# A change to a kernel

A Trainium2 kernel in Tile. Each change is traced through the code before it is run; then its result is given, and at the end why.

## The inputs

From the reference program:

~~~python
D_MODEL = 1024
BATCH = 1
SEQ = 2048
DEPTH = 1
HEAD_DIM = 64
N_HEADS = D_MODEL // HEAD_DIM
N_SB_HEADS = N_HEADS // 2
N_CA_HEADS = N_HEADS - N_SB_HEADS
D_SB = N_SB_HEADS * HEAD_DIM
D_CA = N_CA_HEADS * HEAD_DIM
D_IN = 3 * D_SB + 3 * D_CA
D_FF = 4 * D_MODEL
CHUNK = 64
LEFT_CHUNKS = 8
BAND = (LEFT_CHUNKS + 1) * CHUNK
REL_CLIP = 128
N_REL = 2 * REL_CLIP + 1
Q_BLOCK = 128
EPS = 1e-6
NEG_INF = -1e30
kernel_name = "hybrid_stickbreak_chunkrel_adaln_encoder"
_drawn_inputs = setup_inputs
def setup_inputs(seed: int = 0) -> dict:
    key = jax.random.key(seed)
    ks = jax.random.split(key, 16)
    f32 = jnp.float32
    x = jax.random.normal(ks[0], (BATCH, SEQ, D_MODEL), f32)
    c = jax.random.normal(ks[1], (BATCH, D_MODEL), f32)
    g_norm1 = 1.0 + 0.01 * jax.random.normal(ks[2], (DEPTH, D_MODEL), f32)
    w_in = jax.random.normal(ks[3], (DEPTH, D_MODEL, D_IN), f32) * D_MODEL ** -0.5
    g_q = 1.0 + 0.01 * jax.random.normal(ks[4], (DEPTH, HEAD_DIM), f32)
    g_k = 1.0 + 0.01 * jax.random.normal(ks[5], (DEPTH, HEAD_DIM), f32)
    rel_bias = 0.1 * jax.random.normal(ks[6], (DEPTH, N_CA_HEADS, N_REL), f32)
    w_o = jax.random.normal(ks[7], (DEPTH, D_MODEL, D_MODEL), f32) * D_MODEL ** -0.5
    g_norm2 = 1.0 + 0.01 * jax.random.normal(ks[8], (DEPTH, D_MODEL), f32)
    w1 = jax.random.normal(ks[9], (DEPTH, D_MODEL, D_FF), f32) * D_MODEL ** -0.5
    w2 = jax.random.normal(ks[10], (DEPTH, D_FF, D_MODEL), f32) * D_FF ** -0.5
    w_ada = jax.random.normal(ks[11], (DEPTH, D_MODEL, 6 * D_MODEL), f32) * (0.5 * D_MODEL ** -0.5)
    b_ada = 0.01 * jax.random.normal(ks[12], (DEPTH, 6 * D_MODEL), f32)
    return {"x": x, "c": c, "g_norm1": g_norm1, "w_in": w_in, "g_q": g_q, "g_k": g_k,
            "rel_bias": rel_bias, "w_o": w_o, "g_norm2": g_norm2, "w1": w1, "w2": w2,
            "w_ada": w_ada, "b_ada": b_ada}
def setup_inputs(seed=0):
    import zlib
    import numpy as np
    out = dict(_drawn_inputs(seed))
    spreads = {}
    factors = {'g_norm1': 8.0, 'g_q': 8.0, 'g_k': 8.0, 'rel_bias': 8.0, 'g_norm2': 8.0, 'b_ada': 3.443}
    for name, (base, spread) in spreads.items():
        noise = np.random.default_rng([zlib.crc32(name.encode()), seed]).standard_normal(out[name].shape)
        drawn = base * np.exp(spread * noise) if base else spread * noise
        out[name] = __import__('jax').numpy.asarray(drawn.astype(out[name].dtype))
    for name, factor in factors.items():
        out[name] = (out[name] * factor).astype(out[name].dtype)
    return out
~~~

## The kernel

This version passes the check below. Parts that the changes do not touch are left out, as marked.

~~~python
from contextlib import ExitStack
from itertools import product
import concourse.bass as bass
import concourse.tile as tile
from concourse import mybir
from concourse.masks import make_identity
from concourse._compat import with_exitstack
F32 = mybir.dt.float32
F32R = mybir.dt.float32r
BF16 = mybir.dt.bfloat16
AF = mybir.ActivationFunctionType
ALU = mybir.AluOpType
# ... lines 13 to 21 left out
KT = D // P
# ... lines 23 to 37 left out
        pl, tag, bufs = self.homes.pop(0)
        self.homes.append((pl, tag, bufs))
        return pl.tile(shape, dtype, tag=tag, name=name, bufs=bufs)
class Later:
    def __init__(self):
        self.jobs = []
    def add(self, ticks, job):
        self.jobs.append([ticks, job])
    def tick(self):
        for j in self.jobs:
            j[0] -= 1
        now = [j for j in self.jobs if j[0] <= 0]
        self.jobs = [j for j in self.jobs if j[0] > 0]
        for j in now:
            j[1]()
    def flush(self):
        while self.jobs:
            self.jobs.pop(0)[1]()
@with_exitstack
def encoder_kernel(ctx, tc, xT, c, g1, g2, w_in, w_rest, gqk, bias, w_o, w1, w2, w_ada, b_ada, out):
    nc = tc.nc
    act, dve, pool, sp = nc.scalar, nc.vector, nc.gpsimd, nc.sync
# ... lines 60 to 63 left out
    dram = ctx.enter_context(tc.tile_pool(name="dram", bufs=1, space=DRAM))
# ... lines 65 to 75 left out
        return {i: dram.tile(shape, F32, name=name + "_".join(map(str, i))) for i in product(*map(range, counts))}
# ... lines 77 to 102 left out
    small = {t: [cols[:, 8 * (4 * i + j) : 8 * (4 * i + j) + 1] for j in range(4)] for i, t in enumerate(("m0", "m1", "l", "r"))}
# ... lines 104 to 106 left out
    later = Later()
# ... lines 108 to 152 left out
        pr = pp.tile([P, TB], F32, tag="ps", name=f"pr{tg}")
# ... lines 154 to 156 left out
    def norm_apply(which, x, k, dst, pl, tg):
        j = 3 * which * KT + k
        a, b = aff[:, which, k : k + 1], mod[:, j : j + 1]
        hi, lo = dst[k][:, 0, :], dst[k][:, 1, :]
# ... lines 161 to 167 left out
    def store_qk(kind, ca, ps, st, pair, tb, g=None):
        if g is None:
# ... lines 170 to 173 left out
        at = (ca, tb, pair)
        sp.dma_start(scr_k[at].rearrange("l d t -> d l t") if kind else scr_q[at], st.bitcast(F32))
# ... lines 176 to 179 left out
    def load_residual(g, n, pl):
        xr = temp(f"xr{g}_{n}") if drain else pl.tile([P, TB], F32, tag="xr", name=f"xr{g}_{n}")
# ... lines 182 to 186 left out
    if True:
# ... lines 188 to 216 left out
                raws[key, 0] = ring.tile([P, KT, CW], F32, tag="r8", name=f"wr{key[0]}_{p}")
                src = w_in[p]
            else:
                raws[key, m] = ring.tile([P, KT // 2, TB], F32, tag="r8", name=f"wr{key[0]}_{p}_{m}")
# ... lines 221 to 247 left out
        def pump():
            while coming and free[0]:
                weight_parts(*coming.pop(0))
        scales = []
        def scale_last():
            for x in scales:
                x[0] += 1
            while scales and scales[0][0] == 2:
# ... lines 256 to 258 left out
        def project(key, tb, ht, last):
# ... lines 260 to 280 left out
            for tt in range(4):
# ... lines 282 to 291 left out
                if kind == 2:
# ... lines 293 to 296 left out
                    for hf, sv in enumerate(svs):
# ... lines 298 to 322 left out
                if tt == 3:
# ... lines 324 to 328 left out
                    for n in range(4):
                        later.add(3 + n // 2, lambda n=n: turn(n))
                yield
        def prepare_wo(n):
            raw = stp.tile([P, KT, P], F32, tag="bg", name=f"wo{n}", bufs=2)
            sp.dma_start(raw, w_o[n])
            def rest():
                hi, lo = (stp.tile([P, KT, P], F32R, tag="st", name=f"wo{x}{n}") for x in "hl")
                split(hi, lo, raw)
                for l, w in enumerate((hi, lo)):
# ... lines 339 to 349 left out
        jobs = [(0, 3, 3), (0, 6, 3), (0, 6, 2), (2, 3, 2), (2, 2, 2), (0, 8, 3), (0, 8, 2), (2, 0, 2), (2, 1, 2)]
        jobs += [(0, p, t) for p in (4, 10) for t in (3, 2)]
        jobs += [(1, p, t) for p, t in ((6, 1), (6, 0), (8, 1), (8, 0), (4, 1))]
        keys = list(dict.fromkeys((f, p) for f, p, _ in jobs))
        loads = [(key, m) for key in keys for m in range(1 if key[1] < 4 else 2)]
        count = {key: 4 if key[1] < 4 else KT for key in keys}
        def load_raws(*q):
            while loads and len(raws) - sum(len(wts.get(k, ())) >= (4 if k[1] < 4 else 4 * m + 4) for k, m in raws) < 3:
                load_raw(*loads.pop(0), *q)
        def load_x(tb, q=None):
            xts[tb] = []
            for k in range(KT):
                xt = xp.tile([P, TB], F32, tag="xt", name=f"xt{tb}_{k}")
                (q or sp).dma_start(xt, xT[k * P : (k + 1) * P, tb * TB : (tb + 1) * TB])
                xts[tb].append(xt)
        def start_norm(tb, wait, more):
            tg = f"a{tb}"
            acc = norm_sums(np_, lambda k: xts[tb][k], tg)
            def second():
                dg = norm_rstd(np_, pq, acc, tg)
                def third():
                    r = norm_spread(pq, dg, tg)
                    for k, x in enumerate(xts[tb]):
# ... lines 373 to 396 left out
        load_x(3, osp)
# ... lines 398 to 404 left out
                wraw.append(ring.tile([P, 2, 3, CW], F32, tag="r8", name=f"wf{k}"))
# ... lines 406 to 456 left out
        for k in range(KT):
# ... lines 458 to 475 left out
            if k == KT - 3:
                load_raw(*loads.pop(0), osp)
                load_x(2, osp)
# ... lines 479 to 481 left out
            for m, p in enumerate(first):
# ... lines 483 to 490 left out
        sp = osp
        load_raws()
        for m, p in enumerate(first):
# ... lines 494 to 502 left out
        def hook(job, n):
            if (job, n) == ((0, 3, 3), 1):
# ... lines 505 to 508 left out
            if (job, n) == ((0, 6, 3), 2):
                norms.flush()
                end_norm(2, h_tile(2), 0, KT // 2)
            if (job, n) == ((0, 6, 3), 3):
                end_norm(2, hts[2], KT // 2, KT)
            if (job, n) == ((0, 6, 2), 1):
                load_x(1)
            if (job, n) == ((0, 4, 3), 0):
                start_norm(1, 5, 3)
            if (job, n) == ((0, 10, 2), 0):
                norms.flush()
                end_norm(1, h_tile(1))
                load_x(0)
                behind.add(2, lambda: start_norm(0, 3, 2))
            if (job, n) == ((1, 6, 1), 2):
                norms.flush()
                end_norm(0, h_tile(0), 0, KT // 2)
            if (job, n) == ((1, 6, 1), 3):
                end_norm(0, hts[0], KT // 2, KT)
            if (job, n) == ((1, 6, 0), 1):
                sp.dma_start(scr_h, whole[0].bitcast(F32))
        def run_job(n):
            nonlocal credit
            key, t = jobs[n][:2], jobs[n][2]
            last = n + 1 == len(jobs) or jobs[n + 1][:2] != key
            load_raws()
            if last and key != keys[-1]:
                after = keys[keys.index(key) + 1]
                coming.extend((after, m) for m in range(len(wts.get(after, ())), count[after]))
            bank = project(key, t, hts[t], last)
            for b in range(2 if key[1] < 4 else 4):
                hook(jobs[n], b)
# ... lines 541 to 543 left out
                later.tick()
                credit += (2.4 if key[0] else 1.65) if key[1] > 3 else 1.0 * key[0]
                while todo and credit > 0:
                    cost, job = todo.pop(0)
                    job()
# ... lines 549 to 552 left out
        for n in range(len(jobs) - 1):
            run_job(n)
        for _, job in todo:
            job()
# ... lines 557 to 561 left out
    if True:
# ... lines 563 to 568 left out
        sp = nc.sync
# ... lines 570 to 603 left out
            def add():
                pool.tensor_tensor(o[rows, :], o[rows, :], tmp[rows, :], op=ALU.add)
                if u.h % 2:
                    wait(6 if u.g == 3 else 2, lambda: keep(u, o))
            soon.append(add)
        def wait(steps, job):
            soon.append(job if steps == 1 else lambda: wait(steps - 1, job))
        def keep(u, o):
            os = op.tile([P, 2, TB], F32R, tag="os", name=f"os{u.nm}", bufs=1)
            split(os[:, 0, :], os[:, 1, :], o, pool)
            q = act if u is units[-1] else sp
# ... lines 615 to 650 left out
        class SB(Unit):
# ... lines 652 to 659 left out
            def load(self):
                if self.first:
                    pend["q"] = load_q(0, self.h, self.g)
                    pend["last"] = [None] * 4
                self.q = pend["q"]
                self.carry = pend["last"]
                self.k = self.shared("k", lambda: load_k(0, self.h, self.c, 1, f"{self.g}_{self.c}"))
            def load_values(self):
                self.v = self.shared("v", lambda: load_v(0, self.h, self.c, 1, f"{self.g}_{self.c}"))
            def shared(self, what, get):
                if self.g < 3:
                    pend[what] = get()
# ... lines 672 to 680 left out
            def soft1(self, qi):
# ... lines 682 to 690 left out
                op, begin = (ALU.max, masked[:, :n]) if self.diag else (ALU.add, zero.to_broadcast([P, n]))
                dve.tensor_tensor_scan(
                    pt[:, 1 : n + 1], z[:, :n], begin, 1.0 if self.diag else before, op0=ALU.mult, op1=op,
# ... lines 694 to 702 left out
        class CA(Unit):
# ... lines 704 to 710 left out
            def load(self):
                h, g, nk = self.h, self.g, self.nk
                self.q = load_q(1, h, g)
                if g == 3:
                    k, self.bt = pend["ca"]
                    self.k = k[:, TB:]
                    return
                self.k = load_k(1, h, g, nk // TB, f"{g}")
                self.bt = op.tile([P, WIN], F32, tag="bias", name=f"bias{h}_{g}", bufs=2)
                n = min(WIN, nk)
                sp.dma_start(self.bt[:, :n], scr_b[h,][:, :n])
                pend["ca"] = self.k, self.bt
# ... lines 723 to 785 left out
        class Filler:
            def __init__(self, make, *x):
                self.tiles, self.ws, self.loaders = [], [], []
                self.gen = make(self, *x)
                self.src = next(self.gen)
            def fetch(self, n):
                while len(self.tiles) < n:
                    pl = (hx2, hxp, hxp)[turn[0] % 3]
                    turn[0] += 1
                    for k in range(len(self.tiles), len(self.tiles) + KT // 2):
                        t = pl.tile([P, 2, TB], F32R, tag="hx", name=f"fx{turn[0]}_{k}")
                        sp.dma_start(t.bitcast(F32), self.src(k))
                        self.tiles.append(t)
            def ahead(self):
                if self.src:
                    self.fetch(KT // 2)
                self.load()
            def load(self):
                if self.loaders:
                    self.ws.append(self.loaders.pop(0)())
            def first(self):
                while self.loaders:
                    self.load()
                return self.ws
            def moving(self):
                if self.src:
                    self.fetch(KT)
                return self.tiles
        def fill_qkv(self, tb, ht, pieces):
            self.tiles = ht or []
            wide = [p for p in pieces if p in VALS]
            def narrow_load(piece, i):
                w = ring.tile([P, KT // 2, 2, CW], F32R, tag="r8", name=f"fw{tb}_{piece}_{i}")
# ... lines 819 to 822 left out
                    w = ring.tile([P, 2, 2, TB], F32R, tag="r8", name=f"fw{tb}_{piece}_{k}")
# ... lines 824 to 836 left out
            banks = [(n, j) for n, piece in enumerate(pieces) for j in range(4 if piece in wide else 2)]
            plan = {}
            for n, piece in enumerate(pieces[1:], 1):
                at, old = banks.index((n, 0)) - 1, pieces[n - 1]
                if piece not in wide:
                    times = [(at, 0), (at, 4 if old not in wide else 6 if old == wide[0] else 2)]
                elif old not in wide:
                    times = [(at - 3 + i, 2) for i in range(4)] + [(at, 0), (at, 4)]
                else:
                    times = [(at, 0), (at, 4), (at, 5), (at, 6), (at, 7), (at, 6)]
                for t, job in zip(times, loads(piece)):
                    plan.setdefault(t, []).append((n, job))
# ... lines 849 to 854 left out
            for at, (n, j) in enumerate(banks):
                piece, w = pieces[n], parts[n]
                last = at + 1 == len(banks) or not banks[at + 1][1]
# ... lines 858 to 860 left out
                for k in range(KT):
                    for m, job in plan.pop((at, k), ()):
                        parts[m].update(job())
                    if at + 1 == len(banks) and k in (0, 4):
                        yield "ahead"
                    for i, (a, b) in enumerate(((0, 0), (0, 1), (1, 0))):
# ... lines 867 to 872 left out
                def keep():
# ... lines 874 to 876 left out
                    else:
# ... lines 878 to 881 left out
                        for hf, sv in enumerate(svs):
# ... lines 883 to 892 left out
        def outproj(self, g):
            def load(n):
                w = ring.tile([P, 2, KT, P], F32R, tag="r8", name=f"ow{g}_{n}")
                sp.dma_start(w.bitcast(F32), scr_wo[n,])
                return w
            self.loaders = [lambda n=n: load(n) for n in range(2)]
# ... lines 899 to 903 left out
            for n in range(KT):
# ... lines 905 to 907 left out
                if n + 2 < KT:
                    ws.append(load(n + 2))
# ... lines 910 to 915 left out
                for k in range(KT):
                    for i, (l, m) in enumerate(((0, 0), (0, 1), (1, 0))):
# ... lines 918 to 922 left out
        def finish_row(g, n, ps, xr):
# ... lines 924 to 934 left out
            def add(sq):
                pool.tensor_tensor(rows[g], rows[g], sq, op=ALU.add)
                if n == KT - 1:
                    later.add(3, second)
            def second():
                pv = norm_columns(dense, rows[g], f"m{g}")
                def powers():
                    y = norm_powers(op, pv, f"m{g}")
                    later.add(2, lambda: spread(y))
                later.add(1, powers)
            def spread(y):
                dg = norm_diagonal(op, y, f"m{g}")
                later.add(2, lambda: third(dg))
            def third(dg):
# ... lines 949 to 951 left out
                later.add(1, lambda: dve.tensor_copy(rows[g], pr))
# ... lines 953 to 956 left out
        STEPS = 4
# ... lines 958 to 970 left out
        def fill(part, more=0):
# ... lines 972 to 975 left out
            while credit >= 1 and filler and not rest:
                got = next(filler[0].gen, None)
                if got is None:
# ... lines 979 to 990 left out
        def force(f):
# ... lines 992 to 994 left out
            return None if got is None else callable(got)
        def load(u):
            need = (10,) if u.ca else (2, 3, 0, 1) + ((4,) if u.g == 0 else ())
            if u.g < 2:
                while not all((p, u.g) in have for p in need):
                    for job in soon:
                        job()
                    soon.clear()
                    force(filler[0])
            u.load()
# ... lines 1005 to 1008 left out
        for u in units[:AHEAD]:
            load(u)
        for _ in range(2):
            filler[0].load()
        run_job(len(jobs) - 1)
        units[0].scores(0)
        later.flush()
# ... lines 1016 to 1031 left out
        steps = [(u, st) for u in units for st in range(STEPS)]
        turns = {STEPS * n: 4 if u.ca else 8 for n, u in enumerate(units) if n and u.ca != units[n - 1].ca}
        for i in range(len(steps) + LAG):
            if i % STEPS == 0:
                if i // STEPS + AHEAD < len(units):
                    load(units[i // STEPS + AHEAD])
# ... lines 1038 to 1040 left out
            front, fs = steps[i] if i < len(steps) else (None, 0)
            back, bs = steps[i - LAG] if i >= LAG else (None, 0)
# ... lines 1043 to 1045 left out
            if back is not None:
# ... lines 1047 to 1050 left out
            if front is not None:
                front.soft1(fs)
            while first:
# ... lines 1054 to 1057 left out
            if front is not None:
                front.soft2(fs)
            for job in done:
                job()
            while len(late) > AVLAG:
                value(*late.pop(0))
            if i + 1 < len(steps):
                u, st = steps[i + 1]
                u.scores(st)
            fill(front.weight if front else 0.6, turns.get(i, 0))
            later.tick()
        for u, j in late:
            value(u, j)
        while soon:
            soon.pop(0)()
        later.flush()
    sp = osp
    drain.append(True)
    ph.close()
    NP = DFF // P // 2
    HK = KT // 2
# ... lines 1079 to 1084 stand in the diff
    scr_t = {(i, pr): dram.tile([P, HP, CN], F32, name=f"scr_t{i}_{pr}") for i in DOUBLE for pr in (3, 5, 6, 7)}
    scr_hid = scratch("scr_hid", [P, 2, TB], 2, 8, NP // 2)
    scr_s = scratch("scr_s", [P, 2, TB], 7, NP // 2)
    pm = ctx.enter_context(ExitStack())
    if True:
        opp = pm.enter_context(tc.tile_pool(name="opp", bufs=8, side="right"))
        tp = pm.enter_context(tc.tile_pool(name="tp", bufs=7, side="right"))
        spare = pm.enter_context(tc.tile_pool(name="spare", bufs=1, side="right"))
        accp = pm.enter_context(tc.tile_pool(name="accp", bufs=12, side="right"))
        hop = {k: pm.enter_context(tc.tile_pool(name=f"hop{k}", bufs=1, side="right")) for k in range(2)}
        np2 = pm.enter_context(tc.tile_pool(name="np2", bufs=2, side="right"))
        pp = Banks(zb, zb, ab, db, zb, zb, ab, db)
        fresh, seeded = Banks(zb, zb, db), Banks(ab)
        def operand(src, nm, eng=None, dst=None):
            o = opp.tile([P, 2, TB], F32R, tag="op", name=f"op{nm}") if dst is None else dst
            split(o[:, 0, :], o[:, 1, :], src, eng)
            return o
# ... lines 1102 to 1104 left out
            return homes[-1].tile(shape, dtype, tag="r8", name=name)
        def column_sum(eng, out, a, b, op):
            eng.tensor_tensor(out, a, b, op=op)
            return out
        def temp(nm):
            return tp.tile([P, TB], F32, tag="t", name=f"t{nm}")
        def kept(nm):
            return accp.tile([P, TB], F32, tag="c", name=f"c{nm}")
        def bank(nm, banks=pp):
            return banks.tile([P, TB], F32, tag="ps", name=f"ps{nm}")
        steps, jobs = [], {}
        def at(n, job):
            jobs.setdefault(n, []).append(job)
        hops = {}
        def norm2(tb, step):
            acc = rp.tile([P, TB], F32, tag="r", name=f"r{tb}")
            xs = {}
            def load(k):
                xs[k] = temp(f"xn{tb}_{k}")
                sp.dma_start(xs[k], scr_x[tb, k])
            def add(k):
                x = xs.pop(k)
                act.activation(x if k else acc, x, AF.Square)
                if k:
                    dve.tensor_tensor(acc, acc, x, op=ALU.add)
            def second():
# ... lines 1131 to 1137 left out
                later.add(6, third)
            for k in range(KT):
                at(step + 3 * k, lambda k=k: load(k))
                at(step + 3 * k + 4, lambda k=k: add(k))
            at(step + 3 * KT + 4, lambda: later.add(3, second))
        def right_blocks(mb, k, home):
            y = {}
            tiles = [(nm, 2 * mb + tb, k + HK * kk) for nm, tb, kk in (("11", 1, 0), ("12", 0, 0), ("21", 1, 1), ("22", 0, 1))]
            def load():
                for nm, tb, kk in tiles:
                    y[nm] = home(f"y{mb}_{k}_{nm}")
                    sp.dma_start(y[nm], scr_x[tb, kk])
# ... lines 1150 to 1154 left out
            def less(nm, a, b):
                column_sum(dve, y[nm], y[a], y[b], ALU.subtract)
            def multiply():
                for nm, tb, kk in tiles:
                    dve.tensor_tensor(y[nm], y[nm], rows[tb], op=ALU.mult)
            def shift():
                for nm, tb, kk in tiles:
# ... lines 1162 to 1164 left out
            def scale():
                multiply()
                shift()
                begin()
            def begin():
# ... lines 1170 to 1174 left out
                low(3, "22")
                less("11", "12", "11")
                high(5, "11")
                low(2, "21")
                less("12", "22", "12")
                high(7, "12")
            def rest():
                low(5, "11")
                less("22", "22", "11")
                high(6, "22")
                low(7, "12")
                less("21", "21", "22")
                high(4, "21")
                low(6, "22")
                low(4, "21")
# ... lines 1190 to 1195 stand in the diff
                pass
        class First(Step):
            pair, others = {}, {}
            def __init__(self, mb, j, i):
# ... lines 1200 to 1210 stand in the diff
                    t = raw_pair([P, 2, KT, P], F32, f"w1_{self.mb}_{j}")
                    for s in range(2):
                        d[s] = t[:, s]
                        sp.dma_start(d[s], w1[2 * j + s])
                        d[f"{s + 1}1"] = d[s][:, 0:HK, :].rearrange("p k f -> p (k f)")
                        d[f"{s + 1}2"] = d[s][:, HK:KT, :].rearrange("p k f -> p (k f)")
                return d
            def fetch(self, m=None):
# ... lines 1219 to 1225 stand in the diff
                home = HOME[i]
                if i in (1, 5):
                    d["ps", i] = bank(nm, fresh)
                ps, begun = d["ps", home], i not in (1, 5)
                for k in range(HK):
                    ks = slice(k * P, (k + 1) * P)
                    h = hops[i, k]
                    mm3(
                        ps, self.w[:, 0, ks], self.w[:, 1, ks], h[:, 0, :], h[:, 1, :],
                        k == 0 and not begun, k == HK - 1, begun,
                    )
                if i == 1:
                    d["ps", 6] = bank(f"{nm}_s", seeded)
                    act.copy(d["ps", 6], ps)
                if i in (5, 6):
                    d["p", i] = kept(f"p{nm}")
                    act.copy(d["p", i], ps)
                if i == 3:
                    d["c12"] = self.hidden(column_sum(dve, d["p", 6], ps, d["p", 6], ALU.add))
                if i == 7:
                    d["c22"] = self.hidden(column_sum(dve, d["p", 5], ps, d["p", 5], ALU.add), 3)
                if i == 2:
                    c11 = self.hidden(kept(f"y{nm}"), 1, ps)
                    def rest():
                        c12, c22 = d["c12"], d["c22"]
                        t1 = column_sum(dve, kept(f"a{nm}"), c12, c11, ALU.subtract)
                        self.keep(5, t1)
                        d["t2"] = column_sum(dve, kept(f"b{nm}"), c22, t1, ALU.subtract)
                        self.keep(6, d["t2"])
                        self.keep(7, column_sum(dve, c12, c22, c12, ALU.subtract))
                    later.add(3, rest)
                if i == 4:
                    c21 = self.hidden(kept(f"z{nm}"), 2, ps)
                    def end():
                        self.keep(4, column_sum(dve, kept(f"e{nm}"), c21, d["t2"], ALU.subtract))
                        del First.pair[self.mb, self.j]
                    later.add(3, end)
            def hidden(self, c, i=None, src=None):
                if src is not None:
                    act.activation(c, src, AF.Relu)
                def square():
                    if src is None:
                        act.activation(c, c, AF.Relu)
                    act.activation(c, c, AF.Square)
                    if i:
                        later.add(2, lambda: self.keep(i, c))
                later.add(2, square)
                return c
            def keep(self, i, src):
                dst = scr_hid[self.mb, i, self.j // 2][:, self.j % 2, :]
                o = First.others.pop((self.mb, self.j, i), None)
                if o is None:
                    sp.dma_start(dst, src)
                    return
                column_sum(dve, o, src, o, ALU.subtract)
                later.add(2, lambda: sp.dma_start(dst, o))
            def other(self, i):
                o = First.others[self.mb, self.j, i] = temp(f"o{self.nm}_{i}")
                sp.dma_start(o, scr_hid[1, i, self.j // 2][:, self.j % 2, :])
        def second_sums(j, step):
            t = []
            def load():
                t.append(raw_pair([P, 2, 2, TB], F32, f"w2s_{j}"))
                for s in range(2):
                    sp.dma_start(t[0][:, s].rearrange("p r n -> p (r n)"), w2[2 * j + s])
# ... lines 1291 to 1297 stand in the diff
            for n, x in enumerate(sums):
                at(step + n + (0 if j else 4), lambda x=x: out(*x))
        class Second(Step):
            tiles = frees = 2
            banks, raws, whole = {}, {}, {}
            def __init__(self, mb, i, j):
                self.mb, self.i, self.j, self.nm = mb, i, j, f"{mb}_{i}_{j}"
            def load(self):
                mb, i, j = self.mb, self.i, self.j
                t = raw_pair([P, 2, 2, TB], F32, f"hw{self.nm}")
                h, w = t[:, 0], t[:, 1]
                sp.dma_start(h, scr_hid[mb, i, j // 2])
                if i in (1, 2, 4):
                    r, s = {1: (0, 0), 2: (0, 1), 4: (1, 1)}[i]
                    for q in range(2):
                        sp.dma_start(w[:, q, :], w2[2 * (j + q) + s][:, r * TB : (r + 1) * TB])
                else:
                    sp.dma_start(w, scr_s[i - 1 if i < 7 else 0, j // 2])
                Second.raws[mb, i, j // 2] = h, w
            def prepare(self):
                mb, i, j = self.mb, self.i, self.j
                h, w = Second.raws[mb, i, j // 2]
                self.h = operand(h[:, j % 2, :], f"h{self.nm}")
                self.w = operand(w[:, j % 2, :], f"v{self.nm}")
# ... lines 1322 to 1334 left out
            def out(self, n, ps):
                mb, i, d = self.mb, self.i, Second.whole
                if i == 1:
                    d["s", n] = kept(f"s{self.nm}_{n}")
                    act.copy(d["s", n], ps)
                if i == 6:
                    column_sum(dve, d["s", n], ps, d["s", n], ALU.add)
                if i == 5:
                    column_sum(dve, d["s", n], ps, d["s", n], ALU.add)
# ... lines 1344 to 1348 left out
        def update(mb, r, odd, loads, adds, home=None, last=False):
            xs = {}
            def fetch(n):
                xs[n] = x = (home or temp)(f"xu{mb}_{r}{odd}_{n}")
                sp.dma_start(x, scr_x[2 * mb + odd, HK * r + n])
            def add(n):
                x, row = xs[n], HK * r + n
                weigh(x, Second.whole["s", n], row)
                dst = rows_of(out, mb, row, odd) if last else scr_x[2 * mb + odd, row]
                later.add(3, lambda: sp.dma_start(dst, x))
            for n in range(HK):
                at(loads[n], lambda n=n: fetch(n))
                at(adds[n], lambda n=n: add(n))
        def plain(mb, i):
            f = len(steps)
            steps.extend(Second(mb, i, j) for j in range(NP))
# ... lines 1365 to 1379 left out
                    update(mb, 0, 0, spread(11, 12, 13, 14), spread(16, 17, 18, 19))
                    update(mb, 1, 0, spread(15, 16, 17, 21), spread(20, 21, 22, 25), None, True)
            return f
        def outer_sums(i, m, step):
            t = []
            def load():
                t.append(raw_pair([P, 2, 2, TB], F32, f"wt{i}_{m}"))
                for a in range(2):
                    if i in (3, 7):
                        sp.dma_start(t[0][:, a], scr_s[i - 1 if i < 7 else 0, HP // 2 * a + m])
                        continue
                    r, s = {2: (0, 1), 4: (1, 1)}[i]
                    j = HP * a + 2 * m
                    for q in range(2):
                        sp.dma_start(t[0][:, a, q, :], w2[2 * (j + q) + s][:, r * TB : (r + 1) * TB])
# ... lines 1395 to 1401 stand in the diff
            for n, x in enumerate(todo):
                at(step + n, lambda x=x: sums(*x))
        class Outer(Step):
            raws, banks, outs = {}, {}, {}
            def __init__(self, i, q, k):
                self.i, self.q, self.pr, self.k = i, q, OUTER[q], k
                self.nm = f"{i}_{self.pr}_{k}"
                self.tiles, self.frees = 2 - k % 2, 1 + k % 2
            def load(self):
                i, pr = self.i, self.pr
                t = Outer.raws[i, pr] = raw_pair([P, HP, CN], F32, f"l{self.nm}")
                if (i, pr) in scr_t:
                    sp.dma_start(t, scr_t[i, pr])
                    return
                a, h = {1: (0, 0), 2: (1, 0), 4: (1, 1)}[pr]
                if i in (3, 7):
                    for m in range(HP // 2):
                        src = scr_s[i - 1 if i < 7 else 0, HP // 2 * a + m]
                        sp.dma_start(t[:, 2 * m : 2 * m + 2], src[:, :, h * CN : (h + 1) * CN])
                    return
                r, s = {2: (0, 1), 4: (1, 1)}[i]
                src = w2.rearrange("(j s) p d -> s p j d", s=2)[s]
                sp.dma_start(t, src[:, HP * a : HP * (a + 1), r * TB + h * CN : r * TB + (h + 1) * CN])
            def prepare(self):
                i, k = self.i, self.k
                self.r = operand(halves[self.pr, k // 2][:, k % 2, :], f"r{self.nm}")
                if k % 2 == 0:
                    o = Outer.l = opp.tile([P, 2, 2, CN], F32R, tag="op", name=f"ol{self.nm}")
                    split(o[:, 0], o[:, 1], Outer.raws[i, self.pr][:, k : k + 2, :])
                self.l = Outer.l
            def run(self):
                pr, k = self.pr, self.k
                home = HOME[pr]
                for n in range(2):
                    if k == 0 and pr in (1, 5):
                        Outer.banks[pr, n] = bank(f"{self.nm}_{n}", fresh)
                    ps = Outer.banks[home, n]
                    ns = slice(n * P, (n + 1) * P)
                    begun = pr not in (1, 5)
                    mm3(
                        ps, self.l[:, 0, k % 2, ns], self.l[:, 1, k % 2, ns], self.r[:, 0, :], self.r[:, 1, :],
                        k == 0 and not begun, k == HP - 1, begun,
                    )
                if k == HP - 1:
                    for n in range(2):
                        self.end(n)
            def end(self, n):
# ... lines 1449 to 1452 left out
                for b, done in {5: (("22", 0),), 6: (("12", 0),), 3: (("12", 1),), 7: (("22", 1),), 2: (("11", 1),), 4: (("21", 1),)}.get(pr, ()):
                    for x, mb, row, odd, last in Outer.outs[b, n]:
                        weigh(x, ps, row)
                        if done:
                            dst = rows_of(out, mb, row, odd) if last else scr_x[2 * mb + odd, row]
                            later.add(2, lambda dst=dst, x=x: sp.dma_start(dst, x))
            def load_x(self, b):
                home = kept if self.i == 7 and b in ("22", "11") else temp
                for n in range(2):
                    Outer.outs[b, n] = []
                    for r, odd in {2: ((0, 1),), 3: ((0, 0),), 4: ((1, 1),), 7: ((1, 1), (1, 0))}[self.i]:
                        mb, row = 2 - int(b[1]), HK * r + 2 * (int(b[0]) - 1) + n
                        x = home(f"xo{self.i}_{b}_{n}{odd}")
                        sp.dma_start(x, scr_x[2 * mb + odd, row])
                        Outer.outs[b, n].append((x, mb, row, odd, self.i != 7 or (mb and not odd)))
        halves = {}
        def half(i, pr, g):
            mb, a = {1: (1, 0), 5: (0, 0), 3: (0, 1), 2: (1, 1)}[pr]
            t = halves[pr, g] = hop[g].tile([P, 2, TB], F32, tag=f"h{pr}_{g}", name=f"r{i}_{pr}_{g}")
            sp.dma_start(t, scr_hid[mb, i, HP // 2 * a + g])
        def half_sum(i, pr, g):
            x, y = {6: (3, 5), 7: (6, 1), 4: (2, 6)}[pr]
            t = hop[g].tile([P, 2, TB], F32, tag=f"h{pr}_{g}", name=f"r{i}_{pr}_{g}")
            column_sum(dve, t, halves[x, g], halves[y, g], ALU.subtract)
            halves[pr, g] = t
        def outer(i, plan):
            f = len(steps)
            steps.extend(Outer(i, q, k) for q in range(7) for k in range(HP))
            for g in range(HP // 2):
                for pr, (begin, gap) in plan["load"].items():
                    at(begin + gap * g, lambda pr=pr, g=g: half(i, pr, g))
                for pr, (begin, gap) in plan["sum"].items():
                    at(begin + gap * g, lambda pr=pr, g=g: half_sum(i, pr, g))
            for q in range(7):
# ... lines 1487 to 1493 stand in the diff
            def __init__(self, g, n, at):
                self.g, self.n = g, n
                self.tiles = 0 if at else KT
                self.frees = KT if at == KT - 1 else 0
            def fetch(self, *ks):
                for k in range(*ks):
                    m = Mixed.parts[k] = opp.tile([P, 2, TB], F32R, tag="op", name=f"opm{self.g}_{k}")
                    sp.dma_start(m.bitcast(F32), scr_m[self.g, k])
            def load(self):
                g, n = self.g, self.n
                self.w = resident.pop(n, None)
                if self.w is None:
                    self.w = ring.tile([P, 2, KT, P], F32R, tag="r8", name=f"wo{g}_{n}")
                    sp.dma_start(self.w.bitcast(F32), scr_wo[n,])
            def load_row(self):
                g, n = self.g, self.n
                self.xr = kept(f"xr{g}_{n}")
                sp.dma_start(self.xr, xT[n * P : (n + 1) * P, g * TB : (g + 1) * TB])
            def run(self):
                g, n = self.g, self.n
                w = self.w
                ps = bank(f"o{g}_{n}")
                for k in range(KT):
                    m = Mixed.parts[k]
                    mm3(ps, w[:, 0, k, :], w[:, 1, k, :], m[:, 0, :], m[:, 1, :], k == 0, k == KT - 1)
                self.then()
                residual(g, n, ps, self.xr)
                later.add(2, stores.pop())
        LEFT = 3
# ... lines 1523 to 1529 stand in the diff
            steps += [First(mb, j, i) for j in range(NP) for i in OUTER]
            end = len(steps)
            for j in range(NP):
                f = steps[begin + 7 * j]
                if mb:
                    second_sums(j, begin + 7 * j + 2)
                else:
                    outer_sums(DOUBLE[j // 4], j % 4, begin + 7 * j + 5)
                    if j < HP:
                        for i, n in ((3, 2), (2, 5), (7, 2), (4, 5)):
# ... lines 1540 to 1550 stand in the diff
                    begins = end + 1 + 10 * k
                    pieces = right_blocks(0, k, temp)
                    for n, m in ((0, 0), (4, 4), (5, 5), (6, 6), (7, 2), (9, 3)):
                        at(begins + n, pieces[m])
                for i in PLAIN:
                    plain(1, i)
                for n in range(end, len(steps), 2):
                    at(n - 7 - max(0, end + 4 - n) // 2, steps[n].load)
            else:
                at(begin - 8, steps[begin].load)
                at(begin - 6, steps[begin].fetch)
        def plain_loads(f, leads):
# ... lines 1563 to 1569 stand in the diff
        for i, p in ((7, 6), (2, 5), (3, None), (4, None)):
            f = outer(i, plan)
            e = len(steps)
            if p:
                plain_loads(plain(0, p), [12, 11, 11, 11, 9, 8])
            plan = {"load": {1: (f + 6, 2), 5: (f + 17, 2), 3: (f + 30, 2), 2: (f + 46, 2)}}
            plan["sum"] = {6: (e + 1 if i == 7 else f + 38, 2), 7: (e + 4, 2), 4: (e + 8, 2)}
        blocks = [right_blocks(1, k, kept if k else temp) for k in range(HK)]
        def some(k, *ns):
            for n in ns:
                blocks[k][n]()
        left = filler.pop(0)
        def row():
            while force(left) is False:
                pass
            while len(stores) > 2:
                stores.pop(0)()
            return force(left)
        steps[0].fetch(0, KT // 2)
# ... lines 1589 to 1591 left out
        steps[0].fetch(KT // 2, KT - 2)
        row()
        some(0, 1)
        steps[0].fetch(KT - 2, KT)
        row()
        some(0, 2)
        some(1, 0)
        while row() is not None:
            pass
        while stores:
            stores.pop(0)()
        hx.close()
        hop.update({k: pm.enter_context(tc.tile_pool(name=f"hop{k}", bufs=1)) for k in (2, 3)})
        for n in set(resident) - set(range(KT - LEFT, KT)):
            del resident[n]
        for m in range(LEFT):
            steps[m].load()
        pieces = ((0, 3), (1, 1)), ((1, 2), (2, 0)), ((1, 3), (2, 1)), ((2, 2), (3, 0)), ((2, 3), (3, 1)), ((3, 2),), ((3, 3),)
        for n, now in enumerate(pieces):
            for k, m in now:
                at(n, lambda k=k, m=m: some(k, m))
        ready, used = KT, 0
# ... lines 1614 to 1632 stand in the diff
        later.flush()
def _lay_out(i):
    import numpy as np
    rel = np.clip(np.arange(640)[None, :] - np.arange(P)[:, None], -128, 128) + 128
    col = lambda v: v.reshape(-1, P).T
    return {
        "xT": i["x"][0, ::-1].T,
        "c": i["c"][0],
        "g1": col(i["g_norm1"][0]),
        "g2": col(i["g_norm2"][0]),
        "w_in": i["w_in"][0][:, : 4 * CW].reshape(KT, P, 4, CW).transpose(2, 1, 0, 3),
        "w_rest": i["w_in"][0][:, 4 * CW :].reshape(KT, P, 4, TB).transpose(2, 1, 0, 3),
        "gqk": np.stack([np.concatenate([i[n][0]] * 2) for n in ("g_q", "g_k")], axis=1),
        "bias": i["rel_bias"][0][:, rel],
        "w_o": i["w_o"][0].reshape(KT, P, KT, P).transpose(2, 1, 0, 3),
# ... lines 1648 to 1668 left out
~~~

## The check

Each version is built for the chip and then run in the instruction-level simulator with its race detector on. The run must end, and the outputs must be finite and agree with the reference within bounds. A version can fail by a data race, a semaphore race, a deadlock, NaN or inf, wrong values, a read of memory that it has not written, or a refusal by the build. The simulator fills memory that was never written with NaN and refuses most reads of bytes that still belong to an earlier tile. Tile gives a tile its slot at its first write; tiles of one tag take their slots in the order in which the code first writes them, while other ready work may be reordered; a deadlock over slots is found when the kernel is built.

## Change 1, to the kernel above

~~~diff
--- before.py
+++ after.py
@@ -1079,6 +1079,7 @@
     PLAIN = (1, 6, 5)
     DOUBLE = (7, 2, 3, 4)
     OUTER = (1, 5, 6, 3, 7, 2, 4)
+    OUTER_NAME = {1: "11", 2: "12", 4: "22"}
     HOME = {1: 1, 2: 1, 5: 5, 3: 5, 6: 6, 7: 6, 4: 6}
     HP = NP // 2
     CN = TB // 2
@@ -1190,6 +1191,8 @@
             return load, scale, mixed, rest, multiply, shift, begin
         class Step:
             tiles = frees = 1
+            def ready(self):
+                return True
             def prepare(self):
                 pass
             def run(self):
@@ -1200,11 +1203,13 @@
                 self.mb, self.j, self.i, self.nm = mb, j, i, f"{mb}_{j}_{i}"
                 if mb and j == 0 and i in OUTER[:2]:
                     self.tiles = self.frees = 0
+            def ready(self):
+                return OUTER_NAME.get(self.i, self.i) in First.pair.get((self.mb, self.j), ())
             def prepare(self, home=None):
                 if (home is None) != (self.tiles > 0):
                     return
                 d, i = First.pair[self.mb, self.j], self.i
-                self.w = operand(d[{1: "11", 2: "12", 4: "22"}.get(i, i)], f"w{self.nm}", dst=home)
+                self.w = operand(d[OUTER_NAME.get(i, i)], f"w{self.nm}", dst=home)
             def load(self):
                 d, j = First.pair.setdefault((self.mb, self.j), {}), self.j
                 if not d:
@@ -1219,7 +1224,7 @@
                 d = self.load()
                 for n in range(4) if m is None else (m,):
                     pr, a, b, op = ((5, "21", "22", ALU.add), (6, 5, "11", ALU.subtract), (3, "12", 6, ALU.subtract), (7, "11", "21", ALU.subtract))[n]
-                    d[pr] = column_sum(pool if self.mb and self.j < 2 else dve, d["21"] if pr == 7 else temp(f"s{self.nm}_{pr}"), d[a], d[b], op)
+                    d[pr] = column_sum(dve, d["21"] if pr == 7 else temp(f"s{self.nm}_{pr}"), d[a], d[b], op)
                 return d
             def run(self):
                 d, i, nm = First.pair[self.mb, self.j], self.i, self.nm
@@ -1291,7 +1296,7 @@
             def out(i, dst, a, b, op):
                 tile = {nm: t[0][:, s, r, :] for nm, s, r in (("11", 0, 0), ("21", 0, 1), ("12", 1, 0), ("22", 1, 1))}
                 column_sum(dve, tile[dst], tile[a], tile[b], op)
-                sp.dma_start(scr_s[i - 1 if i < 7 else 0, j // 2][:, j % 2, :], tile[dst])
+                later.add(2, lambda: sp.dma_start(scr_s[i - 1 if i < 7 else 0, j // 2][:, j % 2, :], tile[dst]))
             at(step - (6 if j else 0), load)
             sums = ((5, "22", "21", "22", ALU.add), (7, "21", "11", "21", ALU.subtract))
             sums += ((6, "11", "22", "11", ALU.subtract), (3, "12", "12", "11", ALU.subtract))
@@ -1395,7 +1400,7 @@
             def sums(pr, dst, a, b, op):
                 v = {nm: t[0][:, h, :, c * CN : (c + 1) * CN] for nm, h, c in (("11", 0, 0), ("12", 1, 0), ("21", 0, 1), ("22", 1, 1))}
                 column_sum(dve, v[dst], v[a], v[b], op)
-                sp.dma_start(scr_t[i, pr][:, 2 * m : 2 * m + 2, :], v[dst])
+                later.add(2, lambda: sp.dma_start(scr_t[i, pr][:, 2 * m : 2 * m + 2, :], v[dst]))
             at(step - 6, load)
             todo = ((5, "22", "21", "22", ALU.add), (7, "21", "11", "21", ALU.subtract))
             todo += ((6, "11", "22", "11", ALU.subtract), (3, "12", "12", "11", ALU.subtract))
@@ -1487,7 +1492,7 @@
                 at(f + HP * q - 12, steps[f + HP * q].load)
             for pr, b in ((5, "22"), (6, "12"), (2, "11"), (4, "21")):
                 s = steps[f + HP * OUTER.index(pr)]
-                at(f + HP * OUTER.index(pr) + 1, lambda s=s, b=b: s.load_x(b))
+                at(f + HP * OUTER.index(pr) - 5, lambda s=s, b=b: s.load_x(b))
             return f
         class Mixed(Step):
             parts = {}
@@ -1523,7 +1528,7 @@
         steps += [Mixed(0, (KT - LEFT + n) % KT, n) for n in range(KT)]
         for n in range(KT):
             steps[n].then = lambda n=n: (
-                steps[n + LEFT].load() if n + LEFT < KT else steps[KT].fetch() if n + LEFT == KT else None
+                steps[n + LEFT].load() if n + LEFT < KT else steps[KT].load() if n + LEFT == KT else None
             )
         for mb in (1, 0):
             begin = len(steps)
@@ -1540,11 +1545,10 @@
                             at(begin + 7 * j + n, lambda i=i, f=f: f.other(i))
                 if j > mb:
                     at(begin + max(7 * j - 13, 2 if mb else -6), f.load)
+                if j > mb or mb and j:
                     for m in range(4):
-                        at(begin + 7 * j - 9 + (m if j > 1 else 0), lambda f=f, m=m: f.fetch(m))
+                        at(begin + (m + 1 if mb and j == 1 else 7 * j - 9 + (m if j > 1 else 0)), lambda f=f, m=m: f.fetch(m))
             if mb:
-                for m, n in enumerate((-1, -1, 1, 2)):
-                    at(begin + n, lambda m=m, f=steps[begin + 7]: f.fetch(m))
                 norm2(1, begin + 18)
                 norm2(0, begin + 48)
                 for k in range(HK):
@@ -1563,7 +1567,7 @@
             for m in range(0, NP, 2):
                 at(f + m - (leads.pop(0) if leads else 7), steps[f + m].load)
         f = plain(0, 1)
-        plain_loads(f, [])
+        plain_loads(f, [9])
         e = len(steps)
         plan = {"load": {1: (f - 5, 1), 5: (f - 1, 1), 3: (f + 4, 2), 2: (f + 18, 2)}}
         plan["sum"] = {6: (f + 9, 2), 7: (f + 13, 2), 4: (f + 44, 2)}
@@ -1614,19 +1618,22 @@
         ahead = iter(steps[1:])
         nxt = next(ahead)
         for n, s in enumerate(steps):
-            while nxt is not None and ready - used + nxt.tiles <= 8:
+            while nxt is not None and ready - used + nxt.tiles <= 8 and nxt.ready():
                 nxt.prepare()
                 ready += nxt.tiles
                 nxt = next(ahead, None)
             for m in (0, 1) if n == 0 else (n + 1,):
                 if m < KT:
                     steps[m].load_row()
+            for job in jobs.get(n, ()):
+                job()
             if n == KT - 1:
                 firsts = spare.tile([P, 2, 2, TB], F32R, tag="r8", name="opr")
-                for m in range(2):
-                    steps[KT + m].prepare(firsts[:, m])
-            for job in jobs.get(n, ()):
-                job()
+                steps[KT].prepare(firsts[:, 0])
+                steps[KT].fetch(0)
+                steps[KT + 1].prepare(firsts[:, 1])
+                for m in range(1, 4):
+                    steps[KT].fetch(m)
             s.run()
             used += s.frees
             later.tick()
~~~

### Trace

1. The diff, hunk by hunk.
 - (a) `OUTER_NAME` is named once.
 - (b) `Step.ready` returns True, and `First.ready` tests a key in `First.pair`.
 - (c) The sums in `First.fetch` go from pool or dve to dve only.
 - (d), (e) The stores to `scr_s` and `scr_t` are postponed by `later.add(2, ...)`.
 - (f) `load_x` of an `Outer` moves from `+ 1` to `- 5` (tags "t" and "c", DRAM `scr_x`).
 - (g) The last Mixed hooks call `steps[KT].load()` instead of `fetch()`.
 - (h) The fetches of pair (1,1) move to begin+1..begin+4.
 - (i) `plain_loads(f, [9])`.
 - (j) The main loop gains the `ready()` gate. Jobs now run before the `firsts` preparation, and the fetches are split around it.

2. Hunks (a), (b), (j): can a step run unprepared? KT = 8, so begin = 8 for mb = 1.
 - Steps 1..7 prepare nothing.
 - Step 8 (i=1) needs "11" in pair (1,0). The load comes in the run of n = 5 (`n + LEFT == KT`, LEFT = 3).
 - At n = 6 the gate passes, and `prepare()` returns because tiles = 0. Step 9 needs key 5, which is absent until n = 7.
 - At n = 7 `prepare(firsts[:, 0])` reads d["11"]. `fetch(0)` writes d[5], `prepare(firsts[:, 1])` reads d[5], and fetches 1..3 follow. Each name is written before it is read.
 - At n = 8 ready = 8 and used = 8. Steps 10..14 (6, 3, 7, "12", "22") all have keys, so ready becomes 13.

3. Hunk (h): pair (1,1) is first used at step 15.
 - `fetch(0)` at n = 9 calls `self.load()`, then writes d[5].
 - At n = 10 steps 15 and 16 prepare, making 7 live operands.
 - `fetch(1)` at 10, `fetch(2)` at 11 and `fetch(3)` at 12 open the gate for 6, 3 and 7 well before steps 17, 18 and 19.
 - Pair (1,2) loads at begin+2 and fetches at begin+5..8, against a start of begin+14.
 - For mb = 0, j = 0 loads at begin-8 and fetches at begin-6. j = 1 loads at begin-6 and fetches at begin-2.
 - No step is left without `self.w`.

4. Hunk (c): d[7] overwrites d["21"] in `fetch(3)`. Its other reader, the sum for 5, is in `fetch(0)`, earlier in code. All operands are fp32 SBUF, legal on dve.

5. Hunks (d), (e): does a postponed store see altered bytes?
 - The destinations are "22", "21", "11" and "12", each written once. The later sums only read "22" and "11".
 - The lambda's `dst` and `pr` belong to their own call.
 - A `scr_s` store from pair j is emitted two ticks late. Its readers, among them the `outer_sums` loads in mb = 0 and the `Second` loads of mb = 1, come in later sections. The tightest printed case is j = 15, whose four sums fall at begin+107..110. The stores are out by begin+112, where the section ends. `plain(1, 1)` reads `w2`, not `scr_s`, so nothing early reads them.
 - The `scr_t` stores have a similar distance.

6. Hunk (f), slots. NP = 16 and HP = 8. In outer(7) "22" holds four kept tiles from f+3 to f+39, and "11" now holds four from f+35. The four "s" tiles of mb = 0 make 12, equal to `bufs=12`. Temps: "12" holds four (f+11 to f+31) and "21" four from f+43, out of 7. No cycle follows.

7. Hunk (f), DRAM order. `load_x` reads `scr_x[2 * mb + odd, row]` and Tile keeps the order of the code. Is every store to that row emitted before the earlier load? After the residual, the writers are `update` (through `later.add(3, ...)`) and the outs of i = 7.
 - i = 7 reads r = 1, odd 1 and 0.
 - i = 2 reads (0, odd 1), i = 3 reads (0, odd 0), and i = 4 reads (1, odd 1).

8. The printed `update(mb, 0, 0, spread(11, 12, 13, 14), spread(16, 17, 18, 19))` writes (r 0, odd 0). The `if` above it is left out, but the sums identify its place.
 - After i = 5, "s" holds P1+P6+P5, the part that goes with P3. P3's outs are exactly (0, 0).
 - The neighbouring `update(mb, 1, 0, ..., None, True)` writes straight to `out`. That is only right once P7's share of (1, 0) is in, so this is mb = 0 after outer(7), hence plain(0, 5).
 - Its sixteen steps are f'..f'+15, so adds at f'+16 onward fit: "s" is complete only after f'+15.

9. The loop `((7, 6), (2, 5), (3, None), (4, None))` puts outer(3) directly after plain(0, 5), so f = f'+16.
 - For pr = 5, b = "22", `OUTER.index(5)` = 1. The new time is f+8-5 = f+3 = f'+19. The old time was f+9 = f'+25.
 - The tiles have mb = 2-2 = 0, odd = 0 and row = 2*(2-1)+n = 2, 3, so the source is `scr_x[0, 2]` and `scr_x[0, 3]`.

10. The update of those rows.
 - n = 2 adds in the jobs of f'+18. `later.add(3)` counts down in the ticks ending f'+18, 19 and 20, so the store is emitted at the end of f'+20.
 - n = 3 adds at f'+19 and stores at the end of f'+21.
 - The load is emitted in the jobs of f'+19, before both stores. Tile then sees a read followed by a write and makes the store wait for the read. The load receives the row without the "s" share.
 - The old f'+25 followed both stores.

11. What becomes of the stale tile? In `end`, P5-, P3- and P7-related banks are weighed onto x. For i = 3, `self.i != 7` makes last true, so x goes to `out`. Rows 2 and 3 of odd block 0, mb = 0, lose the P1+P6+P5 contribution of the second matmul, weighted by the gate. The bytes were written earlier (the residual), so they are finite and initialised. The missing share is a large Strassen-type partial product that should largely combine with P3, so the error is of the outputs' own size.

12. The other early loads.
 - outer(3) "12" reads rows 0 and 1 at f+11, after their stores at f'+18 and f'+19.
 - outer(7) starts 32 steps after the start of plain(1, 5), past its updates.
 - outer(2) reads (0, 1), last updated before its loads.
 - outer(4) reads (1, 1), long settled.
 - Only outer(3) "22" crosses.

13. Hunk (i) moves one raw-pair load two steps earlier. The first plain(0, 1) load reads `scr_hid[0, 1, 0]`, stored early in the mb = 0 section.

14. Weighing. The gate, slots and engine moves close. The early `load_x` overtakes stores still held in `later`, and Tile orders by code, so neither race nor hang is expected. The offset inside the unseen `spread` is the one inferred element, and it is tightly bound by the end of the sixteen steps. The forecast is finite but wrong output on those rows.

Verdict before the run: it gives wrong values (chance of passing: 6 in 100).

### Result

The version deadlocked.

~~~text
DeadlockException: Deadlock detected!
Tile w2s_2_17785 (needed by I-17786, InstDMACopy from kernel.py::33) is waiting for a slot of tag 'r8' of pool 'spare' (bufs=1); all of that tag's slots are held by w2s_0_17593.
If the tiles on a line above must be live at the same time, raise bufs= for their tag or give some of them another tag.
  line 1671, in kernel: with tile.TileContext(nc) as tc:
~~~

## Trying a fix

`w2s_2` needs the only `spare` slot while `w2s_0` holds it. For j = 0, `second_sums` runs its sums at begin+6..9. The new `later.add(2, ...)` in `out` emits the last store, which reads `w2s_0`, at the end of begin+10. The load of `w2s_2` is due in the jobs of begin+10 (step - 6, step = begin+16). It precedes the read that must free its slot, both on `sp`. The store must be emitted by begin+9; a delay of one tick does that and keeps the postponement. Same slip in `load_x`: at - 5, outer(3)'s "22" likely loads at f'+19, before the update's stores of rows 2 and 3 (ends of f'+20, f'+21; trace steps 9, 10). At - 2 it follows both.

~~~diff
--- before.py
+++ after.py
@@ -1297,5 +1297,5 @@
                 tile = {nm: t[0][:, s, r, :] for nm, s, r in (("11", 0, 0), ("21", 0, 1), ("12", 1, 0), ("22", 1, 1))}
                 column_sum(dve, tile[dst], tile[a], tile[b], op)
-                later.add(2, lambda: sp.dma_start(scr_s[i - 1 if i < 7 else 0, j // 2][:, j % 2, :], tile[dst]))
+                later.add(1, lambda: sp.dma_start(scr_s[i - 1 if i < 7 else 0, j // 2][:, j % 2, :], tile[dst]))
             at(step - (6 if j else 0), load)
             sums = ((5, "22", "21", "22", ALU.add), (7, "21", "11", "21", ALU.subtract))
@@ -1493,5 +1493,5 @@
             for pr, b in ((5, "22"), (6, "12"), (2, "11"), (4, "21")):
                 s = steps[f + HP * OUTER.index(pr)]
-                at(f + HP * OUTER.index(pr) - 5, lambda s=s, b=b: s.load_x(b))
+                at(f + HP * OUTER.index(pr) - 2, lambda s=s, b=b: s.load_x(b))
             return f
         class Mixed(Step):
~~~

The last `w2s_0` store now leaves at the end of begin+9, one step before `w2s_2`; later pairs have more room. `load_x` at f'+22 reads updated rows, and temps there count likely six of seven. The `scr_t` stores keep two ticks. The left-out `raw_pair` rotation, `ring` depth and `spread` are the remaining risk, so passing is likely, not certain. Chance of passing: 72 in 100.

The patched version passed the check.

The pass confirms that emitting the `scr_s` store one tick earlier cures the slot deadlock; nothing was run on a chip. It gives up one of the two ticks of postponement. The `load_x` hunk keeps three of the six steps gained, and no run tested it alone, so its stale load is not proven. That hunk rests on the left-out `spread`, and the forecast's six of seven temps on left-out lines too.

## Why change 1 failed

The rule that decides is the check's slot rule, together with the order of the code, which this kernel keeps for its DMAs on `sp`: a tile's first write takes its slot, and it can do so only after the last use of the tile there before. In the passing kernel the stores of `second_sums` were direct. The last of j = 0 went out at begin+9, one step before the load of j = 2, and that single step was all the room the postponement had.

On a chip. The build stops while the instructions are being ordered, so no program exists and nothing reaches a chip.

The trace in hindsight. Step 5 went wrong. It looked at the postponed stores only for altered bytes and for readers of `scr_s`, and did not ask how long they keep their source tile alive. It ran the last trip, j = 15, and left out j = 0, the one with the extra offset of 4 in `(0 if j else 4)`. Setting `at(step - (6 if j else 0), load)` of j = 2 beside the last store of j = 0 would have shown the overlap. That the two might share a slot was worth asking of a pool declared `name="spare", bufs=1`. Step 14's "neither race nor hang is expected" rests on this gap.

Step 12 also miscounts: outer(7) starts 16 + 112 + 16 = 144 steps after the start of plain(1, 5), not 32, because the `First` steps of mb = 0 and plain(0, 1) stand between. Its conclusion, that outer(7) is past those updates, only gains by this.

Step 6 counts the temps of outer(7) alone, so its "No cycle follows" is not shown for outer(3). By the offsets inferred in steps 8 to 10, six temps of the two `update` calls are live at f'+19, and the two tiles of the `"22"` load make eight against `bufs=7`. The next slot is freed by a store emitted only at the end of f'+19, after that load in the code, so a second wait of the same kind was likely there. The build stopped before it could show.

Steps 8 to 11 name a second fault, the `"22"` load at `- 5` that overtakes the postponed stores of `update`. Their count agrees with the printed code, apart from the inferred offsets. It is likely real, but no run showed it: the build stopped first, and the patched version loads at `- 2`, after both stores by that count. Step 11 also weighs a P3 bank onto this tile; the map printed in `end` gives `"22"` only the banks after 5 and 7, and sends the one after 3 to `"12"`.

To carry over. When a store, or any other use of a tile, is postponed through a queue such as `later`, recount the tile's last use against the first write of the next tile in the same slot. Include the trip with a special offset, here j = 0, as well as the last trip.
